# Hybrid layer with gated pooling, convolution and attention branches and squared-ReLU MLP

A Trainium2 kernel in Tile, and a series of changes to it. Each change is traced through the code, then its result is given.

The kernel streams 140 weight units of [128, 1024] through `raw` tiles, splits each into a high and a low F32R part, and forms every large product as three TensorE matmuls in one PSUM bank. A first loop over `z` makes the query, key, value, convolution and pooling projections. Generators kept in `side` carry the query and key normalisation, attention and pooling work, and `pump` advances them between projections. A loop over eight blocks then gates and merges the three branches, starts the output projection, and is followed by the two feed-forward products, with eight banks accumulating the result. Tile orders all engines by tile accesses and grants each tile a slot of its tag at its first write.

## The inputs

The reference program's inputs, by name, type and shape:

~~~text
x: float32 [1, 512, 1024]
norm_mix: float32 [1, 1024]
w_in: float32 [1, 1024, 7424]
b_gate: float32 [1, 3072]
pool_mix: float32 [1, 4, 128, 128]
pool_scale: float32 [1, 512]
conv_w: float32 [1, 3, 512]
q_gain: float32 [1, 64]
k_gain: float32 [1, 64]
w_pool_up: float32 [1, 512, 1024]
w_conv_out: float32 [1, 512, 1024]
w_attn_up: float32 [1, 256, 1024]
w_o: float32 [1, 1024, 1024]
norm_mlp: float32 [1, 1024]
w_ff1: float32 [1, 1024, 4096]
w_ff2: float32 [1, 4096, 1024]
~~~

## The kernel

This version passes the check below.

~~~python
from collections import deque
from contextlib import ExitStack
import numpy as np
import concourse.bass as bass
import concourse.bass_isa as bass_isa
import concourse.tile as tile
from concourse import mybir
from concourse._compat import with_exitstack
F32 = mybir.dt.float32
F32R = mybir.dt.float32r
BF16 = mybir.dt.bfloat16
AF = mybir.ActivationFunctionType
OP = mybir.AluOpType
PSUM = bass.MemoryType.PSUM
P = 128
D = 1024
S = 512
KC = D // P
EPS = 1e-6
NEG = -1e30
HD = 64
WINDOWS = (2, 4, 8, 16)
OFF_POOL = 0
OFF_B = 512
OFF_C = 1024
OFF_X = 1536
OFF_Q = 2048
OFF_K = OFF_Q + 768
OFF_V = OFF_K + 768
OFF_G = OFF_V + 768
NFF = 32
AHEAD = 1
WARM = 9
VB = 2
QY = 2
NT = 13
NR = 3
LONG = (38, 57)
V_NM, V_NF, V_BG, V_PS, V_CW, V_QG, V_KG = 0, 8, 16, 40, 44, 56, 57
NV = 58
C_M0, C_M1, C_M2, C_ID, C_BD, C_IC = 0, 256, 384, 512, 640, 768
NCONST = C_IC + 4 * 16
def z_order():
    def qkv(p):
        return [(n, (g, p), off + (2 * g + p) * P)
                for g in range(3) for n, off in (("q", OFF_Q), ("k", OFF_K), ("v", OFF_V))]
    def conv(i):
        return [(n, i, off + i * P) for n, off in (("cc", OFF_C), ("cx", OFF_X), ("cb", OFF_B))]
    pool = [("pool", g, OFF_POOL + g * P) for g in range(4)]
    z = qkv(0) + conv(0) + conv(1) + qkv(1) + pool + conv(2) + conv(3)
    gates = [[("gate", (n, m), OFF_G + n * D + m * P) for n in range(3)] for m in range(KC)]
    return z, gates
@with_exitstack
def hybrid_layer(ctx: ExitStack, tc: tile.TileContext, xT, wst, pmix, vecs, consts, outT):
    nc = tc.nc
    z, gates = z_order()
    cpool = ctx.enter_context(tc.tile_pool(name="cpool", bufs=1))
    wpool = ctx.enter_context(tc.tile_pool(name="wpool", bufs=3))
    apool = ctx.enter_context(tc.tile_pool(name="apool", bufs=1))
    ps = ctx.enter_context(tc.tile_pool(name="ps", bufs=8, space=PSUM))
    uid = [0]
    def nm(s):
        uid[0] += 1
        return f"{s}_{uid[0]}"
    def bank():
        return ps.tile([P, S], F32, tag="bank", name=nm("bank"))
    def tmp(dt=F32):
        return apool.tile([P, S], dt, tag="tmp", bufs=NT, name=nm("tmp"))
    def act_tile(tag, bufs, dt=F32):
        return apool.tile([P, S], dt, tag=tag, bufs=bufs, name=nm(tag))
    def xs(dt=F32R):
        return act_tile("xs", 16, dt)
    def br(dt=F32R):
        return act_tile("br", 20, dt)
    def mg(dt=F32R):
        return act_tile("mg", 16, dt)
    ahead = deque()
    rp = None
    n_loaded = [0]
    def raw_unit():
        return wpool.tile([P, 1024], F32, tag="raw", bufs=NR, name=nm("raw"))
    def unit():
        while len(ahead) <= AHEAD and n_loaded[0] < wst.shape[0]:
            raw = raw_unit()
            nc.sync.dma_start(raw, wst[n_loaded[0]])
            ahead.append(split(raw, rp if n_loaded[0] in LONG else wpool))
            n_loaded[0] += 1
        return ahead.popleft()
    def split(raw, pool):
        hi = pool.tile([P, 1024], F32R, tag="wh", name=nm("wh"))
        lo = pool.tile([P, 1024], F32R, tag="wl", name=nm("wl"))
        nc.scalar.activation(hi, raw, AF.Copy)
        nc.vector.tensor_tensor(lo, raw, hi.bitcast(F32), OP.subtract)
        return hi, lo
    def mm3(out, w, cols, x, start, stop):
        (wh, wl), (xh, xl) = w, x
        nc.tensor.matmul(out, wh[:, cols], xh, start=start, stop=False)
        nc.tensor.matmul(out, wh[:, cols], xl, start=False, stop=False)
        nc.tensor.matmul(out, wl[:, cols], xh, start=False, stop=stop)
    def cols(i):
        return slice(i * P, (i + 1) * P)
    warm = cpool.tile([P, S], BF16, name="warm")
    nc.vector.memset(warm, 0.0)
    wb = bank()
    for _ in range(WARM):
        nc.tensor.matmul(wb, warm[:, :P], warm, start=True, stop=True)
    vec = cpool.tile([P, NV], F32, name="vec")
    nc.scalar.preload_act_table_set("natural_log_exp_and_others")
    raw_x, raw_w = [], []
    for k in range(KC):
        if k % 2 == 0:
            raw_w.append(raw_unit())
        half = slice(512 * (k % 2), 512 * (k % 2) + 512)
        nc.sync.dma_start(raw_w[-1][:, half], wst[k // 2, :, half])
        if k == 0:
            nc.sync.dma_start(vec, vecs)
        t = mg(F32)
        nc.sync.dma_start(t, xT[:, k, :])
        raw_x.append(t)
    n_loaded[0] = KC // 2
    cst = cpool.tile([P, NCONST], F32, name="cst")
    nc.sync.dma_start(cst, consts)
    ident = cst[:, C_ID:C_ID + P]
    ones = cpool.tile([P, P], F32, name="ones")
    nc.vector.memset(ones, 1.0)
    epst = cpool.tile([P, 1], F32, name="epst")
    nc.vector.memset(epst, EPS)
    bd = cpool.tile([P, P], F32R, name="bd")
    def split_gain(raw, gain, on_act):
        hi, lo = xs(), xs()
        if on_act:
            nc.scalar.activation(hi, raw, AF.Copy, scale=gain)
        else:
            nc.vector.tensor_scalar(hi, raw, gain, None, op0=OP.mult)
        nc.vector.scalar_tensor_tensor(lo, raw, gain, hi.bitcast(F32), op0=OP.mult, op1=OP.subtract)
        return hi, lo
    def rsqrt_start(total, n):
        v = tmp()
        nc.scalar.activation(v, total, AF.Identity, scale=1.0 / n, bias=epst)
        y = tmp()
        nc.scalar.activation(y, v, AF.Ln)
        nc.scalar.activation(y, y, AF.Exp, scale=-0.5)
        t = tmp()
        nc.scalar.activation(t, y, AF.Square)
        def newton(out):
            nc.vector.scalar_tensor_tensor(t, t, -0.5, v, op0=OP.mult, op1=OP.mult)
            out = t if out is None else out
            nc.vector.scalar_tensor_tensor(out, t, 1.5, y, op0=OP.add, op1=OP.mult)
            return out
        return newton
    class Rstd:
        def __init__(self):
            self.acc = None
        def add(self, t):
            sq = tmp()
            nc.scalar.activation(sq, t, AF.Square)
            if self.acc is None:
                self.acc = sq
            else:
                nc.gpsimd.tensor_tensor(self.acc, self.acc, sq, OP.add)
        def end(self, name):
            b = bank()
            nc.tensor.matmul(b, ones, self.acc, start=True, stop=True)
            r = cpool.tile([P, S], F32, name=name)
            return rsqrt_start(b, D)(r)
    first = [bank() for _ in range(4)]
    x = []
    rs1 = Rstd()
    for kk in range(4):
        hi = wpool.tile([P, 1024], F32R, tag="wh", name=nm("wh"))
        lo = wpool.tile([P, 1024], F32R, tag="wl", name=nm("wl"))
        for k2 in range(2):
            k = 2 * kk + k2
            half = slice(512 * k2, 512 * k2 + 512)
            nc.scalar.activation(hi[:, half], raw_w[kk][:, half], AF.Copy)
            x.append(split_gain(raw_x[k], vec[:, V_NM + k:V_NM + k + 1], False))
            tc.keep_in_program_order(nc.vector.tensor_tensor(
                lo[:, half], raw_w[kk][:, half], hi[:, half].bitcast(F32), OP.subtract))
            rs1.add(raw_x[k])
            if k == KC - 1:
                rstd = rs1.end("rstd")
            for i in range(4):
                mm3(first[i], (hi, lo), cols(4 * k2 + i), x[k], k == 0, k == KC - 1)
    nc.scalar.activation(bd, cst[:, C_BD:C_BD + P], AF.Copy)
    def z_matmul(out):
        w = unit()
        for k in range(KC):
            mm3(out, w, cols(k), x[k], k == 0, k == KC - 1)
    side = deque()
    def pump(gens=None):
        for g in list(side) if gens is None else gens:
            if next(g, None) is None:
                side.remove(g)
    def begin(g):
        if next(g, None) is not None:
            side.append(g)
    at = ExitStack()
    atp = at.enter_context(tc.tile_pool(name="atp", bufs=1))
    vx = {}
    def perm(ap):
        return ap.rearrange("p (l r) -> p r l", r=4)
    def in_order(ap, g):
        return ap if g == 0 else perm(ap)
    def out_order(ap, g):
        return ap if g == 0 else ap.rearrange("p (r l) -> p r l", r=4)
    def qk_evac(kind, idx, b):
        g, p = idx
        gc = V_QG if kind == "q" else V_KG
        zq = tmp()
        nc.vector.tensor_tensor(zq, b, rstd, OP.mult)
        sq, sqh, sql = tmp(), tmp(F32R), tmp(F32R)
        nc.scalar.activation(sq, zq, AF.Square)
        nc.scalar.activation(sqh, sq, AF.Copy)
        nc.gpsimd.tensor_tensor(sql, sq, sqh.bitcast(F32), OP.subtract)
        for _ in range(QY):
            yield 1
        sb = bank()
        nc.tensor.matmul(sb, bd, sqh, start=True, stop=False)
        nc.tensor.matmul(sb, bd, sql, start=False, stop=True)
        newton = rsqrt_start(sb, HD)
        yield 1
        rs = newton(None)
        qn = mg(F32)
        nc.vector.scalar_tensor_tensor(out_order(qn, g), in_order(zq, g), vec[:, gc:gc + 1],
                                       in_order(rs, g), op0=OP.mult, op1=OP.mult)
        qkv[kind, idx] = qn
    def v_evac(kind, idx, b):
        g, p = idx
        vt = tmp()
        nc.vector.tensor_tensor(out_order(vt, g), in_order(b, g), in_order(rstd, g), OP.mult)
        for _ in range(QY):
            yield 1
        tb = bank()
        for j in range(4):
            nc.tensor.transpose(tb[:, cols(j)], vt[:, cols(j)], ident)
        v = atp.tile([P, 4, 192], F32, tag=f"vx{g}", bufs=VB, name=nm("vx"))
        nc.gpsimd.memset(v[:, :, 64:128], 1.0)
        tv = tb.rearrange("p (j c) -> p j c", j=4)
        nc.scalar.activation(v[:, :, 0:64], tv[:, :, 0:64], AF.Copy)
        nc.vector.tensor_copy(v[:, :, 128:192], tv[:, :, 64:128])
        qkv[kind, idx] = v
        if g == 2:
            begin(attention(p))
    qkv = {}
    def attention(p):
        q = [qkv["q", (g, p)] for g in range(3)]
        k = [qkv["k", (g, p)] for g in range(3)]
        v = [qkv["v", (g, p)] for g in range(3)]
        pv, dn = tmp(), tmp()
        m0 = cst[:, C_M0:C_M0 + 256]
        scores = []
        def pairs(ap):
            return ap.rearrange("p (j c) -> p j c", j=2)
        heads = [slice(0, 64), slice(64, 128)]
        for _ in heads:
            scores.append(tuple(br(F32) for _ in range(4)))
        for half in range(2):
            bs = [bank(), bank()]
            for jj in range(2):
                j = 2 * half + jj
                n = 256 if j < 3 else 128
                for b, hs in zip(bs, heads):
                    nc.tensor.matmul(b[:, jj * 256:jj * 256 + n], k[0][hs, cols(j)],
                                     q[0][hs, j * P:j * P + n], start=True, stop=True)
            for b, sc in zip(bs, scores):
                s = sc[half]
                if half == 0:
                    nc.vector.scalar_tensor_tensor(pairs(s), pairs(b), HD ** -0.5,
                                                   m0.unsqueeze(1).to_broadcast([P, 2, 256]),
                                                   op0=OP.mult, op1=OP.add)
                else:
                    nc.vector.scalar_tensor_tensor(s[:, :256], b[:, :256], HD ** -0.5, m0,
                                                   op0=OP.mult, op1=OP.add)
                    nc.vector.scalar_tensor_tensor(s[:, 256:384], b[:, 256:384], HD ** -0.5, m0[:, :P],
                                                   op0=OP.mult, op1=OP.add)
            yield 1
        for g, mc in ((1, C_M1), (2, C_M2)):
            bs = [bank(), bank()]
            for r in range(4):
                for b, hs in zip(bs, heads):
                    nc.tensor.matmul(b[:, cols(r)], k[g][hs, cols(r)], q[g][hs, cols(r)],
                                     start=True, stop=True)
            for b, sc in zip(bs, scores):
                nc.vector.scalar_tensor_tensor(
                    sc[1 + g].rearrange("p (r l) -> p r l", r=4),
                    b.rearrange("p (r l) -> p r l", r=4), HD ** -0.5,
                    cst[:, mc:mc + P].unsqueeze(1).to_broadcast([P, 4, P]), op0=OP.mult, op1=OP.add)
            yield 1
        for sa, sb, s1, s2 in scores:
            s1r, s2r = (s.rearrange("p (r l) -> p r l", r=4) for s in (s1, s2))
            mx = tmp()
            nc.vector.tensor_tensor(perm(mx), s1r, s2r, OP.max)
            for c, s in ((0, pairs(sa)[:, :, :P]), (256, pairs(sb)[:, :, :P]), (P, pairs(sa)[:, :, P:])):
                m = pairs(mx[:, c:c + 256])
                nc.vector.tensor_tensor(m, m, s, OP.max)
            nc.vector.tensor_tensor(mx[:, 384:], mx[:, 384:], sb[:, P:256], OP.max)
            M = tmp()
            nc.gpsimd.partition_all_reduce(M, mx, P, bass_isa.ReduceOp.max)
            for j in range(4):
                n = 256 if j < 3 else 128
                s = (sa, sb)[j // 2][:, 256 * (j % 2):256 * (j % 2) + n]
                nc.vector.tensor_tensor(s, s, M[:, P * j:P * j + n], OP.subtract)
            nc.scalar.activation(sa, sa, AF.Exp)
            nc.scalar.activation(sb[:, :384], sb[:, :384], AF.Exp)
            for s, sr in ((s1, s1r), (s2, s2r)):
                nc.vector.tensor_tensor(sr, sr, perm(M), OP.subtract)
                nc.scalar.activation(s, s, AF.Exp)
            yield 1
        yield 1
        for h in range(2):
            hs, ds = heads[h], heads[1 - h]
            sa, sb, s1, s2 = scores[h]
            vc = slice(64 * h, 64 * h + P)
            pb = bank()
            for r in range(4):
                nc.tensor.matmul(pb[:, cols(r)], v[1][:, r, vc], s1[:, cols(r)], start=True, stop=False)
                nc.tensor.matmul(pb[:, cols(r)], v[2][:, r, vc], s2[:, cols(r)], start=False, stop=True)
            acc = tmp()
            nc.scalar.activation(perm(acc), pb.rearrange("p (r l) -> p r l", r=4), AF.Copy)
            pa = bank()
            s0 = [(sa, sb)[j // 2][:, 256 * (j % 2):256 * (j % 2) + 256] for j in range(4)]
            for n in range(4):
                if n:
                    nc.tensor.matmul(pa[:, cols(n)], v[0][:, n - 1, vc], s0[n - 1][:, P:],
                                     start=True, stop=False)
                nc.tensor.matmul(pa[:, cols(n)], v[0][:, n, vc], s0[n][:, :P], start=n == 0, stop=True)
            nc.vector.tensor_tensor(pv[hs], acc[hs], pa[hs], OP.add)
            nc.vector.tensor_tensor(dn[hs], acc[ds], pa[ds], OP.add)
            if h == 0:
                yield 1
        r, t = tmp(), tmp()
        nc.scalar.activation(r, dn, AF.Ln)
        nc.scalar.activation(r, r, AF.Exp, scale=-1.0)
        nc.vector.scalar_tensor_tensor(t, dn, -1.0, r, op0=OP.mult, op1=OP.mult)
        nc.vector.scalar_tensor_tensor(r, t, 2.0, r, op0=OP.add, op1=OP.mult)
        nc.vector.tensor_tensor(r, pv, r, OP.mult)
        y_attn[p] = split_tile(r, br)
    def split_tile(t, alloc):
        hi, lo = alloc(), alloc()
        nc.scalar.activation(hi, t, AF.Copy)
        nc.vector.tensor_tensor(lo, t, hi.bitcast(F32), OP.subtract)
        return hi, lo
    cu = [atp.tile([P, S + 2], F32, name=f"cu{i}") for i in range(2)]
    for t in cu:
        nc.vector.memset(t[:, 0:2], 0.0)
    pu = [atp.tile([P, S + 16], F32, name=f"pu{i}") for i in range(3)]
    for t in pu:
        nc.vector.memset(t[:, 0:16], 0.0)
    conv_out, conv_z = {}, {}
    def conv_evac(kind, i, b):
        if kind == "cx":
            u = cu[i % 2]
            t = tmp()
            nc.vector.tensor_tensor(t, b, rstd, OP.mult)
            nc.vector.tensor_tensor(u[:, 2:], conv_z["cc", i], t, OP.mult)
            return
        t = tmp()
        nc.vector.tensor_tensor(t, b, rstd, OP.mult)
        conv_z[kind, i] = t
        if kind == "cb":
            u, y = cu[i % 2], tmp()
            cw = [vec[:, V_CW + 3 * i + j:V_CW + 3 * i + j + 1] for j in range(3)]
            nc.scalar.activation(y, u[:, 2:], AF.Copy, scale=cw[2])
            nc.vector.scalar_tensor_tensor(y, u[:, 0:S], cw[0], y, op0=OP.mult, op1=OP.add)
            nc.vector.scalar_tensor_tensor(y, u[:, 1:S + 1], cw[1], y, op0=OP.mult, op1=OP.add)
            nc.vector.tensor_tensor(y, y, t, OP.mult)
            conv_out[i] = split_tile(y, br)
    pool_out = {}
    mixw = []
    def load_mix():
        raw = raw_unit()
        nc.sync.dma_start(raw[:, :4 * P], pmix)
        hi = cpool.tile([P, 4 * P], F32R, name="mixh")
        lo = cpool.tile([P, 4 * P], F32R, name="mixl")
        nc.scalar.activation(hi, raw[:, :4 * P], AF.Copy)
        nc.vector.tensor_tensor(lo, raw[:, :4 * P], hi.bitcast(F32), OP.subtract)
        mixw.extend((hi, lo))
    def pool_evac(g, b):
        w = WINDOWS[g]
        u = pu[0]
        nc.vector.tensor_tensor(u[:, 16:], b, rstd, OP.mult)
        s, step = u, 1
        while step < w:
            o = pu[1] if s is not pu[1] else pu[2]
            nc.gpsimd.tensor_tensor(o[:, 16:], s[:, 16:], s[:, 16 - step:S + 16 - step], OP.add)
            s, step = o, 2 * step
        d = tmp()
        nc.vector.scalar_tensor_tensor(d[:, w - 1:], s[:, 16 + w - 1:], 1.0 / w, u[:, 16 + w - 1:],
                                       op0=OP.mult, op1=OP.subtract)
        ic = cst[:, C_IC + 16 * g:C_IC + 16 * g + w - 1]
        nc.vector.tensor_tensor(d[:, :w - 1], s[:, 16:16 + w - 1], ic, OP.mult)
        nc.vector.tensor_tensor(d[:, :w - 1], d[:, :w - 1], u[:, 16:16 + w - 1], OP.subtract)
        dx = split_tile(d, lambda: tmp(F32R))
        yield 1
        yield 1
        if w > 4:
            yield 1
        yb = bank()
        mm3(yb, mixw, cols(g), dx, True, True)
        sc = vec[:, V_PS + g:V_PS + g + 1]
        hi, lo = br(), br()
        nc.scalar.activation(hi, yb, AF.Copy, scale=sc)
        nc.vector.scalar_tensor_tensor(lo, yb, sc, hi.bitcast(F32), op0=OP.mult, op1=OP.subtract)
        pool_out[g] = hi, lo
    y_attn = {}
    for i, (kind, idx, _) in enumerate(z):
        if i < 4:
            b = first[i]
        else:
            b = bank()
            z_matmul(b)
        waiting = list(side)
        if kind in "qk":
            begin(qk_evac(kind, idx, b))
        elif kind == "v":
            begin(v_evac(kind, idx, b))
        elif kind == "pool":
            if idx == 0:
                load_mix()
            begin(pool_evac(idx, b))
        else:
            conv_evac(kind, idx, b)
        if i > 4:
            pump(waiting)
    res = []
    merged = []
    wo_banks = [None] * 8
    wo_w = {}
    def wo_mm(half, k, outs):
        if k % 2 == 0:
            wo_w[half] = unit()
        for i in range(4):
            mm3(outs[i], wo_w[half], cols(4 * (k % 2) + i), merged[k], k == 0, k == KC - 1)
    attn_w = None
    for m in range(KC):
        gt = []
        for n in range(3):
            b = bank()
            z_matmul(b)
            t = tmp()
            nc.vector.tensor_tensor(t, b, rstd, OP.mult)
            c = V_BG + 8 * n + m
            nc.scalar.activation(t, t, AF.Sigmoid, bias=vec[:, c:c + 1])
            gt.append(t)
            pump()
        if m == 0:
            while side:
                pump()
            at.close()
            rp = ctx.enter_context(tc.tile_pool(name="rp", bufs=1))
            for k in range(KC):
                t = rp.tile([P, S], F32, name=f"res{k}")
                nc.scalar.dma_start(t, xT[:, k, :])
                res.append(t)
        w = unit()
        if m % 4 == 0:
            attn_w = unit()
        ba, bb, bc = bank(), bank(), bank()
        for k in range(4):
            mm3(bb, w, cols(4 + k), conv_out[k], k == 0, k == 3)
        for k in range(2):
            mm3(bc, attn_w, cols(2 * (m % 4) + k), y_attn[k], k == 0, k == 1)
        for k in range(4):
            mm3(ba, w, cols(k), pool_out[k], k == 0, k == 3)
        for t, b in zip(gt, (ba, bb, bc)):
            nc.vector.tensor_tensor(t, t, b, OP.mult)
        nc.vector.tensor_tensor(gt[0], gt[0], gt[1], OP.add)
        nc.vector.tensor_tensor(gt[0], gt[0], gt[2], OP.add)
        merged.append(split_tile(gt[0], mg))
        if m >= 1:
            if m == 1:
                for i in range(4):
                    wo_banks[i] = bank()
            wo_mm(0, m - 1, wo_banks[:4])
    h2 = [None] * KC
    rs2 = Rstd()
    def x2_evac(m):
        nc.vector.tensor_tensor(res[m], res[m], wo_banks[m], OP.add)
        h2[m] = split_gain(res[m], vec[:, V_NF + m:V_NF + m + 1], True)
    for i in range(4, 8):
        wo_banks[i] = bank()
    for k in range(KC - 1):
        wo_mm(1, k, wo_banks[4:])
    wo_mm(0, KC - 1, wo_banks[:4])
    for m in range(4):
        x2_evac(m)
    wo_mm(1, KC - 1, wo_banks[4:])
    for m in range(4, 8):
        x2_evac(m)
    f = []
    def ff1_evac(pair):
        for b in pair:
            t = br(F32) if len(f) < 20 else mg(F32)
            nc.vector.scalar_tensor_tensor(t, b, 0.0, rstd2, op0=OP.max, op1=OP.mult)
            nc.scalar.activation(t, t, AF.Square)
            f.append(t)
    done = []
    for j in range(0, NFF, 2):
        pair = [bank(), bank()]
        w2 = [unit(), unit()]
        for ks in ([range(4)] + [range(k, k + 1) for k in range(4, KC)] if j == 0 else [range(KC)]):
            for b, w in zip(pair, w2):
                for k in ks:
                    mm3(b, w, cols(k), h2[k], k == 0, k == KC - 1)
        done.append(pair)
        if j == 0:
            for t in res:
                rs2.add(t)
        if j >= 2:
            if j == 2:
                rstd2 = rs2.end("rstd2")
            for pair in done:
                ff1_evac(pair)
            done = []
    outs = [bank() for _ in range(8)]
    TAIL = 3
    fs, ws = [], []
    for k in range(NFF):
        ws.append(unit())
        fs.append(split_tile(f[k], lambda: tmp(F32R)))
        if k < NFF - TAIL:
            for m in range(KC):
                mm3(outs[m], ws[k], cols(m), fs[k], k == 0, False)
    for m in range(KC):
        for k in range(NFF - TAIL, NFF):
            mm3(outs[m], ws[k], cols(m), fs[k], False, k == NFF - 1)
        parts = [slice(0, S)] if m < KC - 1 else [slice(0, S // 2), slice(S // 2, S)]
        for t, eng in zip(parts, (nc.sync, nc.scalar)):
            nc.vector.tensor_tensor(res[m][:, t], res[m][:, t], outs[m][:, t], OP.add)
            eng.dma_start(outT[:, m, t], res[m][:, t])
def _chunk(w, c):
    return w[:, c:c + P].reshape(KC, P, P).transpose(1, 0, 2).reshape(P, KC * P)
def _stream(w_in, w_pool_up, w_conv_out, w_attn_up, w_o, w_ff1, w_ff2):
    z, gates = z_order()
    units, long = [], []
    four = np.concatenate([w_in[:, c:c + P] for _, _, c in z[:4]], axis=1).reshape(KC, P, 512)
    for kk in range(4):
        units.append(four[2 * kk:2 * kk + 2].transpose(1, 0, 2).reshape(P, 1024))
    for _, _, c in z[4:]:
        units.append(_chunk(w_in, c))
    def wo(half, kk):
        part = w_o[2 * kk * P:(2 * kk + 2) * P, 512 * half:512 * half + 512]
        return part.reshape(2, P, 512).transpose(1, 0, 2).reshape(P, 1024)
    up = np.concatenate([w_pool_up, w_conv_out], axis=0)
    for m in range(KC):
        for _, _, c in gates[m]:
            units.append(_chunk(w_in, c))
        units.append(_chunk(up, m * P))
        if m % 4 == 0:
            a = w_attn_up[:, m * P:m * P + 512].reshape(2, P, 4, P)
            long.append(len(units))
            units.append(a.transpose(1, 2, 0, 3).reshape(P, 1024))
        if m >= 1 and (m - 1) % 2 == 0:
            units.append(wo(0, (m - 1) // 2))
    for kk in range(4):
        units.append(wo(1, kk))
    for j in range(NFF):
        units.append(_chunk(w_ff1, j * P))
    for k in range(NFF):
        units.append(w_ff2[k * P:(k + 1) * P])
    assert tuple(long) == LONG
    return np.ascontiguousarray(np.stack(units))
def _consts():
    c = np.zeros((P, NCONST), np.float32)
    k = np.arange(P)[:, None]
    rel = np.arange(256)[None, :] - k
    c[:, C_M0:C_M0 + 256] = np.where((rel >= 0) & (rel <= 128), 0.0, NEG)
    rel = rel[:, :P]
    c[:, C_M1:C_M1 + P] = np.where(rel >= 0, 0.0, NEG)
    c[:, C_M2:C_M2 + P] = np.where((rel >= 0) & (rel % 4 == 0), 0.0, NEG)
    c[:, C_ID:C_ID + P] = np.eye(P)
    c[:, C_BD:C_BD + P] = np.kron(np.eye(2), np.ones((HD, HD)))
    for g in range(4):
        c[:, C_IC + 16 * g:C_IC + 16 * g + 16] = 1.0 / np.arange(1, 17, dtype=np.float32)
    return c
def kernel(**inputs):
    import concourse.bacc as bacc
    from concourse.bass_utils import run_bass_kernel_spmd
    a = {k: np.asarray(v) for k, v in inputs.items()}
    a = {k: v if k == "x" else v[0] for k, v in a.items()}
    def per_partition(v):
        return v.reshape(-1, P).T
    vecs = np.concatenate([
        per_partition(a["norm_mix"]), per_partition(a["norm_mlp"]), per_partition(a["b_gate"]),
        per_partition(a["pool_scale"]),
        a["conv_w"].reshape(3, 4, P).transpose(2, 1, 0).reshape(P, 12),
        np.tile(a["q_gain"], 2)[:, None], np.tile(a["k_gain"], 2)[:, None],
    ], axis=1)
    arrays = {
        "xT": a["x"][0].T.reshape(KC, P, S).transpose(1, 0, 2),
        "wst": _stream(a["w_in"], a["w_pool_up"], a["w_conv_out"], a["w_attn_up"], a["w_o"],
                       a["w_ff1"], a["w_ff2"]),
        "pmix": a["pool_mix"].transpose(1, 0, 2).reshape(P, 4 * P),
        "vecs": vecs,
        "consts": _consts(),
    }
    arrays = {k: np.ascontiguousarray(v) for k, v in arrays.items()}
    nc = bacc.Bacc("TRN2", target_bir_lowering=False, num_devices=1)
    args = [nc.dram_tensor(n, v.shape, mybir.dt.from_np(v.dtype), kind="ExternalInput").ap()
            for n, v in arrays.items()]
    args.append(nc.dram_tensor("outT", (P, KC, S), F32, kind="ExternalOutput").ap())
    with tile.TileContext(nc) as tc:
        hybrid_layer(tc, *args)
    r = run_bass_kernel_spmd(nc, [arrays], core_ids=[0])
    got = r.results[0]["outT"]
    return np.ascontiguousarray(got.transpose(2, 1, 0)).reshape(1, S, D)
~~~

## The check

Each version is built for the chip and then run in the instruction-level simulator with its race detector on. The run must end, and the outputs must be finite and agree with the reference within bounds. A version can fail by a data race (a PSUM bank conflict among them), a semaphore race, a deadlock, NaN or inf, wrong values, a read of memory that it has not written, or a refusal by the build. The simulator fills memory that was never written with NaN and refuses most reads of bytes that still belong to an earlier tile. Tile gives a tile its slot at its first write; tiles of one tag take their slots in the order in which the code first writes them, while other ready work may be reordered; a deadlock over slots is found when the kernel is built.

## Change 1, to the kernel above

This one passes the check and is taken as given; later changes start from it.

~~~diff
--- before.py
+++ after.py
@@ -31,10 +31,7 @@
 NFF = 32
 AHEAD = 1
 WARM = 9
-VB = 2
-QY = 2
-NT = 13
-NR = 3
+STEPS = 2
 LONG = (38, 57)
 V_NM, V_NF, V_BG, V_PS, V_CW, V_QG, V_KG = 0, 8, 16, 40, 44, 56, 57
 NV = 58
@@ -65,7 +62,7 @@
     def bank():
         return ps.tile([P, S], F32, tag="bank", name=nm("bank"))
     def tmp(dt=F32):
-        return apool.tile([P, S], dt, tag="tmp", bufs=NT, name=nm("tmp"))
+        return apool.tile([P, S], dt, tag="tmp", bufs=13, name=nm("tmp"))
     def act_tile(tag, bufs, dt=F32):
         return apool.tile([P, S], dt, tag=tag, bufs=bufs, name=nm(tag))
     def xs(dt=F32R):
@@ -78,7 +75,7 @@
     rp = None
     n_loaded = [0]
     def raw_unit():
-        return wpool.tile([P, 1024], F32, tag="raw", bufs=NR, name=nm("raw"))
+        return wpool.tile([P, 1024], F32, tag="raw", bufs=3, name=nm("raw"))
     def unit():
         while len(ahead) <= AHEAD and n_loaded[0] < wst.shape[0]:
             raw = raw_unit()
@@ -212,7 +209,7 @@
         nc.scalar.activation(sq, zq, AF.Square)
         nc.scalar.activation(sqh, sq, AF.Copy)
         nc.gpsimd.tensor_tensor(sql, sq, sqh.bitcast(F32), OP.subtract)
-        for _ in range(QY):
+        for _ in range(STEPS):
             yield 1
         sb = bank()
         nc.tensor.matmul(sb, bd, sqh, start=True, stop=False)
@@ -228,12 +225,12 @@
         g, p = idx
         vt = tmp()
         nc.vector.tensor_tensor(out_order(vt, g), in_order(b, g), in_order(rstd, g), OP.mult)
-        for _ in range(QY):
+        for _ in range(STEPS):
             yield 1
         tb = bank()
         for j in range(4):
             nc.tensor.transpose(tb[:, cols(j)], vt[:, cols(j)], ident)
-        v = atp.tile([P, 4, 192], F32, tag=f"vx{g}", bufs=VB, name=nm("vx"))
+        v = atp.tile([P, 4, 192], F32, tag=f"vx{g}", bufs=2, name=nm("vx"))
         nc.gpsimd.memset(v[:, :, 64:128], 1.0)
         tv = tb.rearrange("p (j c) -> p j c", j=4)
         nc.scalar.activation(v[:, :, 0:64], tv[:, :, 0:64], AF.Copy)
~~~

## Change 2, on top of change 1

~~~diff
--- before.py
+++ after.py
@@ -237,6 +237,7 @@
         nc.vector.tensor_copy(v[:, :, 128:192], tv[:, :, 64:128])
         qkv[kind, idx] = v
         if g == 2:
+            yield 1
             begin(attention(p))
     qkv = {}
     def attention(p):
@@ -248,19 +249,17 @@
         scores = []
         def pairs(ap):
             return ap.rearrange("p (j c) -> p j c", j=2)
-        heads = [slice(0, 64), slice(64, 128)]
-        for _ in heads:
-            scores.append(tuple(br(F32) for _ in range(4)))
-        for half in range(2):
-            bs = [bank(), bank()]
-            for jj in range(2):
-                j = 2 * half + jj
-                n = 256 if j < 3 else 128
-                for b, hs in zip(bs, heads):
+        for h in range(2):
+            hs = slice(64 * h, 64 * h + 64)
+            sa, sb, s1, s2 = (br(F32) for _ in range(4))
+            scores.append((sa, sb, s1, s2))
+            for half, s in ((0, sa), (1, sb)):
+                b = bank()
+                for jj in range(2):
+                    j = 2 * half + jj
+                    n = 256 if j < 3 else 128
                     nc.tensor.matmul(b[:, jj * 256:jj * 256 + n], k[0][hs, cols(j)],
                                      q[0][hs, j * P:j * P + n], start=True, stop=True)
-            for b, sc in zip(bs, scores):
-                s = sc[half]
                 if half == 0:
                     nc.vector.scalar_tensor_tensor(pairs(s), pairs(b), HD ** -0.5,
                                                    m0.unsqueeze(1).to_broadcast([P, 2, 256]),
@@ -271,19 +270,15 @@
                     nc.vector.scalar_tensor_tensor(s[:, 256:384], b[:, 256:384], HD ** -0.5, m0[:, :P],
                                                    op0=OP.mult, op1=OP.add)
             yield 1
-        for g, mc in ((1, C_M1), (2, C_M2)):
-            bs = [bank(), bank()]
-            for r in range(4):
-                for b, hs in zip(bs, heads):
+            for g, mc, s in ((1, C_M1, s1), (2, C_M2, s2)):
+                b = bank()
+                for r in range(4):
                     nc.tensor.matmul(b[:, cols(r)], k[g][hs, cols(r)], q[g][hs, cols(r)],
                                      start=True, stop=True)
-            for b, sc in zip(bs, scores):
                 nc.vector.scalar_tensor_tensor(
-                    sc[1 + g].rearrange("p (r l) -> p r l", r=4),
+                    s.rearrange("p (r l) -> p r l", r=4),
                     b.rearrange("p (r l) -> p r l", r=4), HD ** -0.5,
                     cst[:, mc:mc + P].unsqueeze(1).to_broadcast([P, 4, P]), op0=OP.mult, op1=OP.add)
-            yield 1
-        for sa, sb, s1, s2 in scores:
             s1r, s2r = (s.rearrange("p (r l) -> p r l", r=4) for s in (s1, s2))
             mx = tmp()
             nc.vector.tensor_tensor(perm(mx), s1r, s2r, OP.max)
@@ -303,9 +298,8 @@
                 nc.vector.tensor_tensor(sr, sr, perm(M), OP.subtract)
                 nc.scalar.activation(s, s, AF.Exp)
             yield 1
-        yield 1
         for h in range(2):
-            hs, ds = heads[h], heads[1 - h]
+            hs, ds = slice(64 * h, 64 * h + 64), slice(64 - 64 * h, 128 - 64 * h)
             sa, sb, s1, s2 = scores[h]
             vc = slice(64 * h, 64 * h + P)
             pb = bank()
~~~

The change makes `attention` compute scores and softmax one head at a time with fewer yields, and puts a yield in `v_evac` before `attention(p)` begins. Two things are to be checked: whether `qkv` holds every tile `attention(p)` reads when it begins, and whether the `br` and `tmp` slots can be granted in the new first-write order without waiting on later work.

`z` puts `q`, `k`, `v` of group 2 at entries 6, 7, 8 for p = 0 and 21, 22, 23 for p = 1. Each later entry advances every generator in `waiting` once. `qk_evac` fills `qkv` on its third advance and `v_evac` on its second, so entries 7 and 8 are both stored at entry 10, and the new yield starts `attention(0)` at 11. For p = 1 the numbers are 25 and 26. Groups 0 and 1 finish earlier, so all nine tiles exist.

`br` has 20 slots. At entry 29 two `conv_out` pairs, `y_attn[0]`, three pool pairs and eight score tiles fill them. `conv_out[2]` at entry 30 waits for slots of head 0's four tiles, whose last readers, the `pb` and `pa` matmuls, need two banks and no `br` slot. Those four slots serve `conv_out[2]` and pool 3; head 1's four then serve `y_attn[1]` and `conv_out[3]`.

In code order `attention` holds at most four `tmp` tiles: `pv`, `dn`, `r`, `t`. At entry 16 `q` and `k` of (0, 1) add three each, ten of 13. Every slot comes from work that is already able to run.

Verdict: it passes the check.

Result: the version passed the check.

## Change 3, on top of change 1

~~~diff
--- before.py
+++ after.py
@@ -529,7 +529,7 @@
     return w[:, c:c + P].reshape(KC, P, P).transpose(1, 0, 2).reshape(P, KC * P)
 def _stream(w_in, w_pool_up, w_conv_out, w_attn_up, w_o, w_ff1, w_ff2):
     z, gates = z_order()
-    units, long = [], []
+    units = []
     four = np.concatenate([w_in[:, c:c + P] for _, _, c in z[:4]], axis=1).reshape(KC, P, 512)
     for kk in range(4):
         units.append(four[2 * kk:2 * kk + 2].transpose(1, 0, 2).reshape(P, 1024))
@@ -545,7 +545,6 @@
         units.append(_chunk(up, m * P))
         if m % 4 == 0:
             a = w_attn_up[:, m * P:m * P + 512].reshape(2, P, 4, P)
-            long.append(len(units))
             units.append(a.transpose(1, 2, 0, 3).reshape(P, 1024))
         if m >= 1 and (m - 1) % 2 == 0:
             units.append(wo(0, (m - 1) // 2))
@@ -555,7 +554,6 @@
         units.append(_chunk(w_ff1, j * P))
     for k in range(NFF):
         units.append(w_ff2[k * P:(k + 1) * P])
-    assert tuple(long) == LONG
     return np.ascontiguousarray(np.stack(units))
 def _consts():
     c = np.zeros((P, NCONST), np.float32)
@@ -596,7 +594,7 @@
     args = [nc.dram_tensor(n, v.shape, mybir.dt.from_np(v.dtype), kind="ExternalInput").ap()
             for n, v in arrays.items()]
     args.append(nc.dram_tensor("outT", (P, KC, S), F32, kind="ExternalOutput").ap())
-    with tile.TileContext(nc) as tc:
+    with tile.TileContext(nc, linearize=True) as tc:
         hybrid_layer(tc, *args)
     r = run_bass_kernel_spmd(nc, [arrays], core_ids=[0])
     got = r.results[0]["outT"]
~~~

The change builds the kernel with `linearize=True` on the `TileContext` and drops the `long` list and its assertion from `_stream`. Two things are to be checked: whether each first write to a `raw` tile, those of `raw_w` included, can get one of the three slots in the order as written, and whether `LONG` matches the positions of the `w_attn_up` units.

The loading loop calls `raw_unit()` at k = 0, 2, 4 and 6, so `raw_w` has four tiles of tag `raw`, which has `bufs=3`. Each is first written by `nc.sync.dma_start(raw_w[-1][:, half], wst[k // 2, :, half])`. The only readers, the `AF.Copy` into `hi[:, half]` and the subtraction into `lo[:, half]`, stand in `for kk in range(4)`, after the whole loading loop.

At k = 6 the first three tiles hold all three slots. The DMA into `raw_w[3]` needs a slot, and the earliest release is that of `raw_w[0]`, after its reads at kk = 0. `linearize=True`, as its name says, keeps the order as written, so these ScalarE and VectorE reads stand behind the DMA and may not be taken first. The DMA waits for the reads and the reads wait for the DMA.

The stream has 34 units for `z`, then three gates and `up`, so the `w_attn_up` units stand at 38 and, after 5, 4 and 5 units for m = 1 to 3, at 57. `LONG` matches, and the removed assertion issued no instruction. The slot circle alone stops the build.

Verdict: it deadlocks.

Result: the version deadlocked.

~~~text
DeadlockException: Deadlock detected!
Tile raw_11_103 (needed by I-104, InstDMACopy from kernel.py::111) is waiting for a slot of tag 'raw' of pool 'wpool' (bufs=3); all of that tag's slots are held by raw_2_81, raw_5_89, raw_8_96.
If the tiles on a line above must be live at the same time, raise bufs= for their tag or give some of them another tag.
  line 597, in kernel: with tile.TileContext(nc, linearize=True) as tc:
~~~

## Change 4, on top of change 1

~~~diff
--- before.py
+++ after.py
@@ -72,22 +72,21 @@
     def mg(dt=F32R):
         return act_tile("mg", 16, dt)
     ahead = deque()
-    rp = None
     n_loaded = [0]
     def raw_unit():
-        return wpool.tile([P, 1024], F32, tag="raw", bufs=3, name=nm("raw"))
+        return wpool.tile([P, 1024], F32, tag="raw", bufs=4, name=nm("raw"))
     def unit():
         while len(ahead) <= AHEAD and n_loaded[0] < wst.shape[0]:
             raw = raw_unit()
             nc.sync.dma_start(raw, wst[n_loaded[0]])
-            ahead.append(split(raw, rp if n_loaded[0] in LONG else wpool))
             n_loaded[0] += 1
+            ahead.append(split(raw, 1024))
         return ahead.popleft()
-    def split(raw, pool):
-        hi = pool.tile([P, 1024], F32R, tag="wh", name=nm("wh"))
-        lo = pool.tile([P, 1024], F32R, tag="wl", name=nm("wl"))
-        nc.scalar.activation(hi, raw, AF.Copy)
-        nc.vector.tensor_tensor(lo, raw, hi.bitcast(F32), OP.subtract)
+    def split(raw, n):
+        hi = wpool.tile([P, 1024], F32R, tag="wh", name=nm("wh"))
+        lo = wpool.tile([P, 1024], F32R, tag="wl", name=nm("wl"))
+        nc.scalar.activation(hi[:, :n], raw[:, :n], AF.Copy)
+        nc.vector.tensor_tensor(lo[:, :n], raw[:, :n], hi[:, :n].bitcast(F32), OP.subtract)
         return hi, lo
     def mm3(out, w, cols, x, start, stop):
         (wh, wl), (xh, xl) = w, x
@@ -102,9 +101,13 @@
     for _ in range(WARM):
         nc.tensor.matmul(wb, warm[:, :P], warm, start=True, stop=True)
     vec = cpool.tile([P, NV], F32, name="vec")
+    nc.scalar.dma_start(vec, vecs)
     nc.scalar.preload_act_table_set("natural_log_exp_and_others")
     raw_x, raw_w = [], []
     for k in range(KC):
+        t = mg(F32)
+        nc.sync.dma_start(t, xT[:, k, :])
+        raw_x.append(t)
         if k % 2 == 0:
             raw_w.append(raw_unit())
         half = slice(512 * (k % 2), 512 * (k % 2) + 512)
~~~

The change takes all split weights from `wpool`, gives `raw` four buffers, loads `vec` on the scalar queue and loads each `xT` block before its weights. Two things are to be checked: whether SBUF holds `cpool`, `wpool`, `apool` and `atp` together, and whether three `wh` and `wl` slots suffice while `attn_w` and `wo_w` stay live across iterations of `m`.

`cpool` holds `warm`, `vec`, `cst`, `ones`, `epst`, `bd`, `rstd`, `rstd2`, `mixh` and `mixl`: about 13.5 KiB per partition. `apool` holds 13 + 16 + 20 + 16 = 65 tiles of 2 KiB, 130 KiB. `wpool` holds four `raw` and three each of `wh` and `wl` at 4 KiB, 40 KiB. `atp` needs six `vx` slots of 3 KiB, two `cu` tiles of 2,080 bytes after padding and three `pu` tiles of 2,112: 28.25 KiB. The sum is 211.8 KiB. The Trainium skill's SBUF page gives about 208 KiB usable, so some 24 KiB are left and `atp` does not fit.

At m = 4 `wo_w[0]`, `w` and `attn_w` take the three `wh` and `wl` slots. The next unit waits only for the reads of `w`, which do not need it, so three suffice.

A second fault stands in the loading loop. Its own `t = mg(F32)` load remains, so `raw_x` gets 16 entries and `raw_x[k]` is block `k // 2`. That would spoil values in a run, but the pool space is refused earlier, while the kernel is built.

Verdict: the build refuses it.

Result: the version was refused by the build.

~~~text
ValueError: Not enough space for pool "atp" with 28.25 kb per partition, max_allocated=0 in MemoryType.SB. There was 24.3125 kb per partition left
  Pool allocated at kernel.py:198
  line 603, in kernel: hybrid_layer(tc, *args)
~~~
